# A change to a kernel

A Trainium2 kernel in raw Bass. Each change is traced through the code before it is run; then its result is given, and at the end why.

## The inputs

From the reference program:

~~~python
D_MODEL = 1024
BATCH = 1
SEQ = 256
DEPTH = 2
NORM_EPS = 1e-6
CONV_K = 4
ATTN_HEADS = 8
ATTN_HEAD_DIM = 64
ATTN_WIDTH = ATTN_HEADS * ATTN_HEAD_DIM
DILATED_PATTERNS = ((128, 1), (512, 4), (2048, 16))
ATTN_BLOCK = 128
LRU_WIDTH = D_MODEL // 2
LRU_BLOCKS = 8
LRU_C = 8.0
AB_IN = 3 * ATTN_WIDTH + 2 * LRU_WIDTH
DN_HEADS = 8
DN_HEAD_DIM = 128
DN_WIDTH = DN_HEADS * DN_HEAD_DIM
DN_CHUNK = 64
DN_IN = 4 * DN_WIDTH + 2 * DN_HEADS
XA_HEADS = 4
XA_HEAD_DIM = D_MODEL // XA_HEADS
N_MEM = 256
D_FF = ((8 * D_MODEL // 3 + 127) // 128) * 128
DEPTH_2 = 4
N_MIXERS = 3
CHUNK = 64
RET_HEADS = 4
RET_QK_DIM = D_MODEL // RET_HEADS
RET_V_DIM = 2 * D_MODEL // RET_HEADS
RET_IN = 2 * RET_HEADS * RET_QK_DIM + 2 * RET_HEADS * RET_V_DIM
ROPE_BASE = 10000.0
CONV_WIDTH = 31
GLA_HEADS = 4
GLA_K_DIM = D_MODEL // 2 // GLA_HEADS
GLA_V_DIM = D_MODEL // GLA_HEADS
GLA_IN = 2 * GLA_HEADS * GLA_K_DIM + 2 * GLA_HEADS * GLA_V_DIM
GLA_GATE_RANK = 16
D_FF_2 = 4 * D_MODEL
def setup_inputs(seed=0):
    out = dict(first_inputs(seed))
    for name, value in second_inputs(seed + 1).items():
        if name != "x":
            out[name + "_2"] = value
    return out
def setup_inputs(seed=0):
    import zlib
    import numpy as np
    out = dict(_drawn_inputs(seed))
    spreads = {}
    factors = {'xa_norm': 7.453,
     'xa_mem_norm': 4.996,
     'lru_b_a': 8.0,
     'lru_b_x': 8.0,
     'conv_ln_bias_2': 2.795,
     'ffn2_norm': 3.114,
     'dn_o_norm': 3.157}
    for name, (base, spread) in spreads.items():
        noise = np.random.default_rng([zlib.crc32(name.encode()), seed]).standard_normal(out[name].shape)
        drawn = base * np.exp(spread * noise) if base else spread * noise
        out[name] = jnp.asarray(drawn.astype(out[name].dtype))
    for name, factor in factors.items():
        out[name] = (out[name] * factor).astype(out[name].dtype)
    return out
~~~

## The kernel

This version passes the check below. Parts that the changes do not touch are left out, as marked.

~~~python
from contextlib import ExitStack
import numpy as np
import concourse.bass as bass
from concourse import mybir
NORM_EPS = 1e-6
OUTER = 3
def layout_columns():
    sizes = [("ffn1", 16), ("mix", 16), ("xa", 16), ("xam", 16), ("ffn2", 16), ("fin", 8),
             ("ng", 128), ("cbin", 16), ("cdw", 256), ("cbdw", 8), ("clg", 8), ("clb", 8), ("cbo", 8),
             ("lcw", 16), ("lcb", 4), ("lba", 4), ("lbx", 4), ("lam", 4), ("dcw", 96), ("don", 1),
             ("wab", 128), ("gw1", 256), ("gn", 2), ("alog", 8), ("dtb", 8), ("rdl", 16),
             ("eps", 1), ("invf", 1), ("ident", 128), ("i32", 32)]
# ... lines 13 to 20 left out
        self.block, self.turn, self.outer = block, turn, outer
# ... lines 22 to 33 left out
def stage_table():
# ... lines 35 to 56 left out
    table, block, turn = {}, 0, 0
    for name, kc, groups, width in rows:
        outer = 2 if name in ("c.o", "g.o", "xo0", "xo1", "r0.o", "r3.o") else OUTER if name in ("f1.0.in", "r0.q", "c.in", "g.qk", "r3.q") or name.endswith(".up") else 0
# ... lines 60 to 65 left out
        self.sem, self.value, self.given = sem, {}, 0
# ... lines 67 to 70 left out
    def give(self, key):
        self.given += 1
        assert self.value[key] == self.given, key
        return 1
class Tally:
    def __init__(self, sem):
        self.sem, self.n = sem, 0
# ... lines 78 to 80 left out
def build_program(nc, w, pk, cp, xT_in, mem_in, pos_in, out):
# ... lines 82 to 88 left out
    ST, NBLOCKS = stage_table()
# ... lines 90 to 93 left out
    with ctx:
        def sb(name, n, dt=F32):
            return ctx.enter_context(nc.sbuf_tensor(name, [128, n], dt))
        def sem(name):
            return ctx.enter_context(nc.semaphore(name))
# ... lines 99 to 102 left out
        with ExitStack() as names:
            WL = [names.enter_context(nc.sbuf_tensor(f"WL{i}", [128, 1024], F32R)) for i in range(NRAW)]
            names.enter_context(nc.sbuf_tensor("ROOM", [128, 16], F32))
# ... lines 106 to 115 left out
        RTK = RST[:, 256:258]
# ... lines 117 to 122 left out
        BK = [ctx.enter_context(nc.psum_tensor(f"B{i}", [128, 512], F32)) for i in range(8)]
# ... lines 124 to 143 left out
        s_hi, s_lo = sem("s_hi"), sem("s_lo")
# ... lines 145 to 147 left out
        NN = 25
        POST = [8] + list(range(10, NN, 2))
# ... lines 150 to 154 left out
        sq = Signal(sem("s_sq"), [(n, j) for n in range(NN) for j in ((0, 1, 2, "3a", "3b") if n in POST else range(4))])
        acc = Signal(sem("s_acc"), list(range(NN)))
        part_a = Signal(sem("s_part_a"), POST)
# ... lines 158 to 161 left out
        xn = Signal(sem("s_xn"), [(n, c) for n in POST for c in (range(8) if n < NN - 1 else range(0, 8, 2))])
# ... lines 163 to 175 left out
        gy = Signal(sem("s_gy"), [("dn", j) for j in range(4)] + [("r0", j) for j in range(4)]
                    + [("g", j) for j in range(4)] + [("r3", j) for j in range(4)])
        fin = Signal(sem("s_fin"), [("dn", 0), ("dn", 2)] + [("r0", j) for j in range(4)] + [("g", 0), ("g", 2)]
# ... lines 179 to 214 left out
        c_piv, c_pivot = Signal(sem("s_c_piv"), ["sum"]), Signal(sem("s_c_pivot"), ["p"])
        c_sums, c_mean, c_var, c_rstd = (Signal(sem(n), k) for n, k in (("s_c_sums", [1, 2]), ("s_c_mean", ["m"]), ("s_c_var", ["v"]),
                                                                        ("s_c_rstd", ["r"])))
        c_dev, c_sq = Signal(sem("s_c_dev"), [0]), Signal(sem("s_c_sq"), [0, 2, 4, 6, 7])
# ... lines 219 to 229 left out
        def tensor_program(p):
# ... lines 231 to 248 left out
            def evacuated(name, j, i=0):
                p.wait_ge(s_bank[ST[name].bank(j, i)], ST[name].used(j, i) + 1)
# ... lines 251 to 257 left out
            def multiply(st, j, k, xh, xl, lower=None):
                hi, lo, at = tile(st, j, k)
# ... lines 260 to 265 left out
                if lower is not None and k < 2 and j < 3 and st.outer == 3 and st.name not in ("f1.0.in", "r0.q"):
# ... lines 267 to 270 left out
                    if j == 2:
                        lower(0, k)
                        for j_ in range(3):
                            hi, _, at = tile(st, j_, k)
# ... lines 275 to 288 left out
                if lower is not None:
                    lower(j, k)
                for half in range(2):
                    o, ws = bk[:, cc(half)], slice(at + half * 128, at + half * 128 + 128)
                    mm(o, hi[:, ws], xh, k == 0 and half == 0, False)
                    mm(o, hi[:, ws], xl, False, False)
                    t = mm(o, lo[:, ws], xh, False, k == st.kc - 1)
                t.then_inc(s_block, 1)
            def third(o, hi, lo, ws, xh, xl, first, last):
                mm(o, hi[:, ws], xh, first, False)
                mm(o, hi[:, ws], xl, False, False)
                return mm(o, lo[:, ws], xh, False, last)
            late = []
            def multiply_apart(st, k, hi, lo, at, xh, xl):
                if k == 0:
                    p.wait_ge(s_bank[st.bank(3, 1)], st.used(3, 1))
                oa, ob = BK[st.bank(3, 0)][:, 0:256], BK[st.bank(3, 1)][:, 0:256]
                wa, wb = slice(at, at + 128), slice(at + 128, at + 256)
                a = third(oa, hi, lo, wa, xh, xl, k == 0, k == st.kc - 1)
                if k < st.kc - 4:
                    third(ob, hi, lo, wb, xh, xl, k == 0, False).then_inc(s_block, 1)
                    return
                late.append((ob, hi, lo, wb, xh, xl, False, k == st.kc - 1))
# ... lines 312 to 316 left out
            def multiply_tok(st, j, k, xh, xl):
                hi, lo, at = tile(st, j, k)
# ... lines 319 to 322 left out
                for tb in range(2):
                    o, ts = BK[st.bank(j, tb)][:, :], slice(tb * 128, (tb + 1) * 128)
                    mm(o, xh[:, ts], hi[:, ws], k == 0, False)
                    mm(o, xh[:, ts], lo[:, ws], False, False)
                    t = mm(o, xl[:, ts], hi[:, ws], False, k == st.kc - 1)
                t.then_inc(s_block, 2)
            def gemm(name, hi, lo, hoff=0, loff=0, lower=None):
                st = ST[name]
                for j, k in st.order:
                    yield j, k
                    xh, xl = hi[:, hoff + k * 256:hoff + (k + 1) * 256], lo[:, loff + k * 256:loff + (k + 1) * 256]
# ... lines 334 to 337 left out
            def added(n):
# ... lines 339 to 341 left out
                return mm(BK[7][:, 0:256], ONES[:, :], SQ[:, 0:256], True, n in PRE)
            def total(n):
                if n in PRE:
                    t = added(n)
                else:
                    added(n)
                    p.wait_ge(sq.sem, sq[n, "3b"])
                    t = mm(BK[7][:, 0:256], ONES[:, :], SQ[:, cc(7)], False, True)
                if n in TOK:
                    for tb in range(2):
                        t = mm(BK[7][:, 256 + tb:257 + tb], SQ[:, tb * 128:(tb + 1) * 128], ONES[:, 0:1])
                t.then_inc(s_sums, 1)
                if n in POST and n < NN - 1:
                    keep(5)
            def normed(name, n=None):
                st = ST[name]
                def lower(j, k):
# ... lines 359 to 365 stand in the diff
                            p.wait_ge(h_first.sem, h_first[n])
                        else:
                            p.wait_ge(h_hi.sem, h_hi[n, k])
                    yield j, k
            def through(blocks):
                for jk in blocks:
                    pass
            def to_x(name, hi, lo, signal, of, hoff=0, loff=0):
                for j, k in gemm(name, hi, lo, hoff, loff):
# ... lines 375 to 510 left out
            def deltanet():
# ... lines 512 to 638 left out
                def head_sums(j):
                    bk = small(("dns", j))
                    p.wait_ge(hsq.sem, hsq["dn", j])
# ... lines 642 to 680 left out
                for j, k in gemm("dn.o", R45, R45, 0, 2048):
                    if j == 0 and k % 2 == 0:
                        p.wait_ge(o_lo.sem, o_lo["dn", k // 2])
# ... lines 684 to 741 left out
            def conformer():
# ... lines 743 to 752 left out
                def pivot():
# ... lines 754 to 757 left out
                    mm(BK[7][:, 0:256], ONES[:, :], Cv[:, cc(1)], False, True).then_inc(c_piv.sem, c_piv.give("sum"))
                def sums():
                    p.wait_ge(c_add.sem, c_add["s"])
                    p.wait_ge(c_pivot.sem, c_pivot["p"])
# ... lines 762 to 769 left out
                    mm(BK[7][:, 0:256], ONES[:, :], Cv[:, cc(7)], False, True).then_inc(c_sums.sem, c_sums.give(1))
# ... lines 771 to 878 left out
            for layer in range(2):
                n = 4 * layer
                swiglu(f"f1.{layer}", n)
                (attn_lru, deltanet)[layer]()
                cross(layer, n + 2)
                swiglu(f"f2.{layer}", n + 3)
            total(8)
            for i in range(4):
                (lambda: retention(i), conformer, gla)[i % 3]()
# ... lines 888 to 894 stand in the diff
        def landed(name, j, k):
            last = k == ST[name].kc - 1
            if ST[name].outer and j < 3:
                return (0,) if last and j == 0 else (1,) if (j, k) == (2, 1) else (2,) if last and j == 2 else ()
            return (j,) if last else ()
        def ahead(name):
            st = ST[name]
            if name in ("ab.o", "dn.o"):
# ... lines 903 to 911 stand in the diff
            st = ST[name]
# ... lines 913 to 919 stand in the diff
        def last_gain(c):
            return pc("ng", 15 * 8 + c)
        def gains(name, base=0):
            return lambda c: pc(name, base + c)
        def vector_program(v):
            def lo(t):
                if t < NTILES:
                    v.wait_ge(s_hi, t + 1)
                    v.tensor_tensor(WL[t % NRAW][:, :], SL[t % NRAW][:, :], WH[t % NSPL][:, :].bitcast(F32),
                                    ALU.subtract).then_inc(s_lo, 1)
            def lo_part(part, needs, gives):
                v.wait_ge(needs, 1)
                v.tensor_tensor(WL[0][:, part], SL[0][:, part], WH[0][:, part].bitcast(F32), ALU.subtract).then_inc(gives, 1)
            def walk(name, n=None, skip=0):
                st = ST[name]
                for x, (j, k) in enumerate(st.order):
# ... lines 936 to 941 stand in the diff
            def walk_new(name, n, chunk):
                t = ST[name].block // 4 + 4
                if n == 0:
                    lo_part(slice(0, 256), s_hi_first, s_lo_first)
                    chunk(0)
                    lo_part(slice(256, 1024), s_hi, s_lo)
                    chunk(1)
                    for c in range(2, 8):
                        if c % 2 == 0:
                            lo(c // 2)
# ... lines 952 to 966 stand in the diff
                v.wait_ge(sq.sem, sq[n, j])
                if j > 1:
                    v.wait_ge(V.sem, V.n)
                v.tensor_tensor(SQ[:, 0:512], SQ[:, 0:512], SQ[:, hc(j)], ALU.add).then_inc(V.sem, V.up())
                if j == (2 if n in POST else 3):
                    v.wait_ge(V.sem, V.n)
                    t = v.tensor_tensor(SQ[:, 0:256], SQ[:, 0:256], SQ[:, 256:512], ALU.add)
                    if n in POST:
                        t.then_inc(V.sem, V.up())
                    else:
                        t.then_inc(acc.sem, acc.give(n))
# ... lines 978 to 981 left out
            def done(name, j):
                v.wait_ge(s_block, ST[name].done(j))
                b = ST[name].bank(j)
                return BK[b], s_bank[b]
            def evacuated(name, j):
                v.wait_ge(s_bank[ST[name].bank(j)], ST[name].used(j) + 1)
            def had(key):
                b, value, _ = took[key]
                v.wait_ge(s_small, value)
                return BK[b], s_bank[b]
# ... lines 992 to 1001 left out
            def out_group(name, j, k, n, scale, gain):
                if j >= 2 and k == (5 if ST[name].outer else 3):
                    add_squares(n, j - 1)
                for x in landed(name, j, k):
                    if name in APART and x == 3:
                        v.wait_ge(part_a.sem, part_a[n])
                        bk = ST[name].bank(3, 0)
                        v.scalar_tensor_tensor(X[:, cc(6)], BK[bk][:, 0:256], scale, X[:, cc(6)], ALU.mult, ALU.add).then_inc(s_bank[bk], 1)
                        add_part_a(n)
                        v.wait_ge(s_block, ST[name].done(3))
                        bk = ST[name].bank(3, 1)
                        v.scalar_tensor_tensor(X[:, cc(7)], BK[bk][:, 0:256], scale, X[:, cc(7)], ALU.mult, ALU.add).then_inc(s_bank[bk], 1)
                        continue
                    bk, free = done(name, x)
                    v.scalar_tensor_tensor(X[:, hc(x)], bk[:, :], scale, X[:, hc(x)], ALU.mult, ALU.add).then_inc(free, 1)
                    last = name in ("xo0", "xo1") and x == 3
                    if next_tile(name, x) is not None and not last:
                        lo(next_tile(name, x))
                    evacuated(name, x)
                    if gain is not None:
                        low(n, 2 * x, gain)
                        low(n, 2 * x + 1, gain)
                    if last:
                        lo(next_tile(name, x) - 1)
                        lo(next_tile(name, x))
            def add_to_x(name, n, scale, gain):
                for j, k in walk(name):
                    if name == "f1.1.out" and j == 0 and k in (6, 12):
                        v.memset(PG[4 + k // 12][:, :], 0.0).then_inc(V.sem, V.up())
                    out_group(name, j, k, n, scale, gain)
# ... lines 1032 to 1056 left out
                def chunk(c, t=None):
                    v.wait_ge(V.sem, V.n)
                    if c == 0 and gain is not None:
                        v.scalar_tensor_tensor(R67[:, cc(0)], Y8[:, cc(0)], gain(0), SQ[:, 1024:1280],
                                               ALU.mult, ALU.add).then_inc(h_first.sem, h_first.give(n + 1))
                    v.tensor_tensor(X[:, cc(c)], X[:, cc(c)], Y8[:, cc(c)], ALU.add).then_inc(xn.sem, xn.give((n, c)))
                    if c < 7:
                        scaled(c + 1)
                    if c == 0 and gain is not None:
                        v.wait_ge(h_first.sem, h_first[n + 1])
                        v.wait_ge(xn.sem, xn[n, 0])
                    if t is not None:
                        lo(t)
                    if gain is not None:
                        low(n + 1, c, gain)
# ... lines 1072 to 1088 left out
                def chunk(c, t=None):
                    if c < 7:
                        scaled(c + 1)
                    if t is not None:
                        lo(t)
                    low(9, c, gains("ng"))
# ... lines 1095 to 1319 left out
            def deltanet(gain):
# ... lines 1321 to 1537 left out
                def finish(j):
                    v.wait_ge(fin.sem, fin["dn", j // 2 * 2])
                    v.wait_ge(hz.sem, hz["dn", j])
                    for c in (2 * j, 2 * j + 1):
                        t = v.scalar_tensor_tensor(BIG[:, cc(c)], BIG[:, cc(c)], pc("don"), PG[8][:, cc(c)], ALU.mult, ALU.mult)
                    t.then_inc(gy.sem, gy.give(("dn", j)))
                def rest(j):
                    part_lo("dn", j, BIG[:, hc(j)]).then_inc(o_lo.sem, o_lo.give(("dn", j)))
# ... lines 1546 to 1704 left out
            def conformer(gain, chunk):
                sg, Cv, csq, pivot = PG[0], PG[1], PG[10], SQ[:, 512:768]
                SA, QA = SQ[:, 1024:1536], SQ[:, 1536:2048]
                def take(c):
                    bk, free = had(("ccv", c))
                    v.scalar_tensor_tensor(Cv[:, cc(c)], bk[:, 0:256], pc("cbdw", c), pivot, ALU.add, ALU.subtract).then_inc(free, 1)
                def less_pivot():
                    v.wait_ge(c_pivot.sem, c_pivot["p"])
                    v.tensor_tensor(r3(Cv[:, 0:512]), r3(Cv[:, 0:512]), wide(pivot, 2, 256), ALU.subtract).then_inc(c_dev.sem, c_dev.give(0))
                def add_up(d, a_, b_, signal=None):
                    t = v.tensor_tensor(d, a_, b_, ALU.add)
                    if signal is None:
# ... lines 1717 to 1720 left out
                def taken(c):
                    freed(("ccv", c - 1))
                    freed(("ccv", c))
                for j, k in walk_new("c.in", 13, chunk):
# ... lines 1725 to 1732 stand in the diff
                        c = x // 2
                        z = sg[:, c % 2 * 1024 + x % 2 * 512:c % 2 * 1024 + x % 2 * 512 + 512]
                        bk, free = done("c.in", x)
                        v.tensor_tensor(r3(z), r3(bk[:, :]), RB2, ALU.mult).then_inc(free, 1)
                        if x % 2:
                            evacuated("c.in", x)
                            v.wait_ge(c_sig.sem, c_sig[c])
                            for half in range(2):
# ... lines 1741 to 1746 stand in the diff
                v.wait_ge(c_dev.sem, c_dev[0])
                add_up(SA, Cv[:, hc(0)], Cv[:, hc(1)])
                take(4)
                v.wait_ge(c_sq.sem, c_sq[2])
# ... lines 1751 to 1790 left out
            def gla(gain, chunk):
# ... lines 1792 to 1871 left out
                for j, k in walk("g.r"):
# ... lines 1873 to 1891 left out
                        gate(2)
                        normalize(3)
                    if x == 30:
                        rest(2)
                    if k == 7:
# ... lines 1897 to 1902 stand in the diff
            v.memset(ONES[:, :], 1.0).then_inc(ones.sem, ones.give("ones"))
            v.wait_ge(s_x[0], 16)
            for layer in range(2):
                n = 4 * layer
                swiglu(f"f1.{layer}", n, gains("mix", 8 * layer), lambda c: low(0, c, first_gain))
                (attn_lru, deltanet)[layer](gains("xa", 8 * layer))
                cross(layer, n + 2, gains("ffn2", 8 * layer))
                swiglu(f"f2.{layer}", n + 3, gains("ffn1", 8) if layer == 0 else None)
# ... lines 1911 to 1919 left out
        def scalar_program(a):
            def hi(t):
                if t < NTILES:
                    a.wait_ge(s_w[t % NRAW], 16 * (t // NRAW + 1))
                    if t >= NSPL:
                        a.wait_ge(s_block, 4 * (t - NSPL + 1))
                    a.activation(WH[t % NSPL][:, :], SL[t % NRAW][:, :], ACT.Copy).then_inc(s_hi, 1)
            def hi_part(part, needs, gives):
                a.wait_ge(needs, 16)
                a.activation(WH[0][:, part], SL[0][:, part], ACT.Copy).then_inc(gives, 1)
            def walk(name, n=None, skip=0):
                st = ST[name]
                for x, (j, k) in enumerate(st.order):
# ... lines 1933 to 1940 stand in the diff
                if n == 0:
                    hi_part(slice(0, 256), s_w_first, s_hi_first)
                for c in range(8):
                    if n == 0 and c == 1:
                        hi_part(slice(256, 1024), s_w[0], s_hi)
                    if n == 0 and c and c % 2 == 0:
                        hi(c // 2)
# ... lines 1948 to 1957 stand in the diff
                    hi(t + 3)
                else:
                    hi(4)
                for x, (j, k) in enumerate(walk(name, n, 16 if n else 0)):
                    if n == 17 and x in (16, 20):
# ... lines 1963 to 1966 left out
            def done(name, j, i=0):
                a.wait_ge(s_block, ST[name].done(j))
                b = ST[name].bank(j, i)
                return BK[b], s_bank[b]
            def evacuated(name, j):
                a.wait_ge(s_bank[ST[name].bank(j)], ST[name].used(j) + 1)
            def had(key):
                b, value, _ = took[key]
                a.wait_ge(s_small, value)
                return BK[b], s_bank[b]
# ... lines 1977 to 1979 left out
            def root(n):
# ... lines 1981 to 1986 left out
                a.activation(RST[:, 0:to], BK[7][:, 0:to], ACT.Ln, bias=pc("eps"), scale=1.0 / 1024).then_inc(s_bank[7], 1)
                a.wait_ge(s_bank[7], n + 1)
                a.activation(RST[:, 0:to], RST[:, 0:to], ACT.Exp, scale=-0.5).then_inc(s_rst, 1)
            def square(n, j, src):
                a.activation(SQ[:, hc(j)], src, ACT.Square).then_inc(sq.sem, sq.give((n, j)))
            def high(n, c, gain):
                a.activation(R67[:, cc(c)], X[:, cc(c)], ACT.Copy, scale=gain(c)).then_inc(h_hi.sem, h_hi.give((n, c)))
            def whole(n, chunks, gain):
                for c in chunks:
                    a.activation(H[:, cc(c)], X[:, cc(c)], ACT.Copy, scale=gain(c)).then_inc(full.sem, full.give((n, c)))
            def add_to_x(name, n, gain):
                for j, k in walk(name):
                    if n == 8:
                        rotary(0, j, k)
                    for y in landed(name, j, k):
                        last = name in ("xo0", "xo1") and y == 3
                        if next_tile(name, y) is not None and not last:
                            hi(next_tile(name, y))
                        evacuated(name, y)
                        if gain is not None:
                            high(n, 2 * y, gain)
                            high(n, 2 * y + 1, gain)
                        if n == 8 and y == 3:
                            for x, part in enumerate(("3a", "3b")):
                                a.wait_ge(s_bank[ST[name].bank(3, x)], ST[name].used(3, x) + 1)
# ... lines 2012 to 2014 left out
                        if last:
                            hi(next_tile(name, y) - 1)
                            hi(next_tile(name, y))
# ... lines 2018 to 2023 left out
            def tok_to(name, j, dst, scaled):
                for tb in range(2):
                    bk, free = done(name, j, tb)
                    d = dst(tb)
                    if scaled:
                        a.activation(d, bk[:, :], ACT.Copy, scale=RTK[:, tb:tb + 1]).then_inc(free, 1)
                    else:
                        a.activation(d, bk[:, :], ACT.Copy).then_inc(free, 1)
            def copy_to(name, j, dst):
                bk, free = done(name, j)
                a.activation(dst[:, hc(j)], bk[:, :], ACT.Copy).then_inc(free, 1)
            def to_post(name, n, bias=None):
                for j, k in walk(name):
# ... lines 2037 to 2039 left out
                    if j == 3:
                        for x, part in enumerate(("3a", "3b")):
                            if x == 0:
                                a.wait_ge(part_a.sem, part_a[n])
                            else:
                                a.wait_ge(s_block, ST[name].done(3))
                            c, b = 6 + x, ST[name].bank(3, x)
                            if bias is None:
                                a.activation(SQ[:, cc(c)], BK[b][:, 0:256], ACT.Square).then_inc(sq.sem, sq.give((n, part)))
                                a.activation(Y8[:, cc(c)], BK[b][:, 0:256], ACT.Copy,
                                             scale=last_gain(c) if n == NN - 1 else 1.0).then_inc(s_bank[b], 1)
                            else:
                                a.activation(SQ[:, cc(c)], BK[b][:, 0:256], ACT.Square, bias=bias(c)).then_inc(sq.sem, sq.give((n, part)))
                                a.activation(Y8[:, cc(c)], BK[b][:, 0:256], ACT.Identity, bias=bias(c)).then_inc(s_bank[b], 1)
# ... lines 2054 to 2073 left out
                def chunk(c):
                    a.wait_ge(xn.sem, xn[n, c])
                    if c or n + 1 not in h_first.value:
                        high(n + 1, c, gain)
                return chunk
            def first_norm():
                def chunk(c):
                    if c in XCUT:
                        a.wait_ge(s_x[XCUT.index(c)], 16)
                    high(0, c, first_gain)
                return chunk
            def swiglu(f, n, gain, chunk=None):
                name = f + ".in"
                for j, k in (walk(name, n) if n else walk_new(name, n, chunk)):
                    if n == 0 and (j - 1, k) in MEM_PARTS:
                        mem_copy(MEM_PARTS.index((j - 1, k)))
                    for x in due(name, j, k, n > 0):
# ... lines 2091 to 2095 left out
                        else:
                            a.wait_ge(hid.sem, hid[f, u])
                            a.activation(RB[:, hc(u)], PG[10][:, u % 4 * 512:u % 4 * 512 + 512],
                                         ACT.Copy).then_inc(hid_hi.sem, hid_hi.give((f, u)))
                    if n == 0 and (j, k) == (21, 5):
                        bk, free = had("memsum")
                        a.activation(RT2[:, :], bk[:, 0:256], ACT.Sqrt, bias=pc("eps"), scale=1.0 / 1024).then_inc(free, 1)
                add_to_x(f + ".out", n + 1, gain)
            def mem_copy(x):
                tb, q = x // 2, x % 2
                bk, free = had(("mem", tb, q))
                a.activation(r3(MEM[:, :])[:, 4 * q:4 * q + 4, tb * 128:(tb + 1) * 128], q4(bk[:, :]),
                             ACT.Copy).then_inc(free, 1)
# ... lines 2109 to 2113 left out
            def mem_hi(layer, x, scratch, dst, at):
# ... lines 2115 to 2118 left out
                a.activation(dst[:, at + x * 512:at + x * 512 + 512], scratch[:, hc(x)],
                             ACT.Copy).then_inc(mp_hi.sem, mp_hi.give((layer, x)))
            def part_hi(of, x, src):
                a.activation(R45[:, hc(x)], src, ACT.Copy).then_inc(o_hi.sem, o_hi.give((of, x)))
            def attn_lru(gain):
# ... lines 2124 to 2136 left out
                a.activation(s0, s0, ACT.Exp, scale=-1.0).then_inc(ab_lam.sem, ab_lam.give("e"))
# ... lines 2138 to 2155 left out
                for par in range(2):
                    for part, (dst, do, dw) in enumerate(((PT0, 0, 256), (PT0, 128, 256), (PT1, 0, 128))):
                        bk, free = had(("pt", par, part))
                        d = dst[:, 4 * par * dw:(4 * par + 4) * dw].rearrange("p (n w) -> p n w", w=dw)[:, :, do:do + 128]
                        a.activation(d, q4(bk[:, :]), ACT.Copy).then_inc(free, 1)
                a.wait_ge(ab_rr.sem, ab_rr["r"])
                a.activation(AA, RR, ACT.Exp)
                a.activation(TH, RR, ACT.Tanh, scale=-1.0).then_inc(ab_th.sem, ab_th.give("t"))
# ... lines 2164 to 2180 left out
            def cross(layer, n, gain):
# ... lines 2182 to 2190 left out
                def weights(u):
                    bk, free = had(("xpt", layer, u))
                    a.activation(PT[:, :, u, :], r3(bk[:, :]), ACT.Copy).then_inc(free, 1)
# ... lines 2194 to 2216 left out
            def sd_of(key, dst, width, scale):
                bk, free = had(key)
                a.activation(dst, bk[:, 0:width], ACT.Copy, scale=scale).then_inc(free, 1)
            def inverse_root(sd, key):
                a.activation(sd, sd, ACT.Ln, bias=pc("eps")).then_inc(A.sem, A.up())
                a.wait_ge(A.sem, A.n)
                a.activation(sd, sd, ACT.Exp, scale=-0.5).then_inc(fin.sem, fin.give(key))
            def deltanet(gain):
# ... lines 2225 to 2232 left out
                def taps(g):
                    c, at = (8, 0, 16)[g // 4] + 2 * (g % 4), place(g)
                    evacuated(f"dn.{'kqv'[g // 4]}", g % 4)
                    for half in range(2):
                        t = a.activation(BIG[:, at + half * 256:at + half * 256 + 256], xp[g % 2][:, half, 3:259], ACT.Copy,
                                         scale=pc("dcw", (c + half) * 4 + 3))
# ... lines 2239 to 2248 left out
                def spread(g):
                    bk, free = had(("l2", g))
                    a.activation(PG[3][:, hc(g % 4)], bk[:, :], ACT.Copy).then_inc(free, 1)
# ... lines 2252 to 2259 left out
                def exp_sd(x):
                    for y in range(2):
                        s = PG[3][:, y * 1024:(y + 1) * 1024]
                        a.wait_ge(A.sem, A.n - 1 + y)
                        a.activation(s, s, ACT.Exp, scale=-0.5).then_inc(dn_sd.sem, dn_sd.give(HALVES[2 * x + y]))
# ... lines 2265 to 2271 left out
                def log_gates():
# ... lines 2273 to 2275 left out
                    a.activation(u_, u_, ACT.Exp, scale=-1.0).then_inc(A.sem, A.up())
# ... lines 2277 to 2279 left out
                def mem_high(c):
                    a.wait_ge(s_block, ST["dn.v"].at(3, c) + 1)
# ... lines 2282 to 2284 left out
                def output(q):
                    bk, free = had(("do", q))
                    a.activation(r3(BIG[:, 0:2048])[:, q % 2 * 4:q % 2 * 4 + 4, q // 2 * 128:q // 2 * 128 + 128],
                                 q4(bk[:, :]), ACT.Copy).then_inc(free, 1)
                def corner(r):
                    h = r % 2
                    bk, free = had((("dm", "dyt")[r // 2], 2, h))
                    if r < 2:
                        a.activation(M1[64:128, hc(h)], bk[64:128, :], ACT.Copy).then_inc(free, 1)
                    else:
                        a.activation(q4(YT[0:64, h * 1024:(h + 1) * 1024])[:, :, 64:128], r3(bk[0:64, :], 64), ACT.Copy,
                                     scale=-1.0).then_inc(free, 1)
                def solved(key, q, d):
                    bk, free = had((key, q))
                    a.activation(d[:, hc(q)], bk[:, :], ACT.Copy).then_inc(free, 1)
                def beside(x):
                    if x in (12, 127) or x % 8 == 0 and (8 < x < 72 or x > 96):
                        taps({12: 0, 127: 11}.get(x, x // 8 - (1 if x < 72 else 5)))
                    if x == 13:
                        a.wait_ge(s_rst, 6)
                        bk, free = had("dab")
                        for tb in range(2):
                            t = a.activation(AB[:, tb * 16:(tb + 1) * 16], bk[:, tb * 16:(tb + 1) * 16], ACT.Copy,
                                             scale=RTK[:, tb:tb + 1])
# ... lines 2309 to 2313 left out
                    if x == 20:
                        a.wait_ge(dn_g.sem, dn_g["g"])
                        a.activation(q4(PG[1][:, :]), AB[:, 32:48].unsqueeze(2).broadcast_to([128, 16, 128]),
                                     ACT.Copy).then_inc(dn_wide.sem, dn_wide.give("g"))
                    if x == 27:
                        bk, free = had("dgc")
                        a.activation(GC, bk[:, 0:16], ACT.Copy).then_inc(free, 1)
                    if 30 <= x < 34:
                        bk, free = had(("drw", x - 30))
                        a.activation(RW[:, hc(x - 30)], bk[:, :], ACT.Copy).then_inc(free, 1)
# ... lines 2324 to 2337 left out
                    if x in (59, 62, 63, 64):
                        q = (59, 62, 63, 64).index(x)
                        bk, free = had(("dlt", q))
                        a.activation(LT[:, hc(q)], bk[:, :], ACT.Copy).then_inc(free, 1)
# ... lines 2342 to 2360 left out
                def squared(hd):
                    a.activation(PG[9][:, hc(hd)], BIG[:, hc(hd)], ACT.Square).then_inc(hsq.sem, hsq.give(("dn", hd)))
# ... lines 2363 to 2404 left out
                def finished(j):
                    a.wait_ge(gy.sem, gy["dn", j])
# ... lines 2407 to 2421 left out
            def mlp(i, gain, chunk):
                n, f = 11 + 4 * i, f"m{i}"
                for j, k in walk_new(f + ".up", n, chunk):
                    for x in due(f + ".up", j, k, True):
                        a.wait_ge(hid.sem, hid[f, x])
                        a.activation(RB[:, hc(x)], PG[10][:, x % 4 * 512:x % 4 * 512 + 512],
                                     ACT.Copy).then_inc(hid_hi.sem, hid_hi.give((f, x)))
# ... lines 2429 to 2432 left out
            def rotary(i, j, k):
# ... lines 2434 to 2438 left out
                if j == 1 and k == 1:
# ... lines 2440 to 2442 left out
                    a.activation(LG[:, 0:8], LG[:, 0:8], ACT.Exp, scale=-1.0).then_inc(A.sem, A.up())
# ... lines 2444 to 2449 left out
            def retention(i, gain, chunk):
# ... lines 2451 to 2463 left out
                def finish(hd):
# ... lines 2465 to 2468 left out
                    for x in (2 * hd, 2 * hd + 1):
                        a.activation(R03[:, hc(x)], O[:, hc(x)], ACT.Copy).then_inc(o_hi.sem, o_hi.give((r, x)))
                for hd in range(4):
# ... lines 2472 to 2481 left out
                    for vp in range(2):
                        bk, free = had((r, "o", hd, vp))
                        a.activation(O[:, hc(2 * hd + vp)], bk[:, :], ACT.Copy).then_inc(free, 1)
# ... lines 2485 to 2498 left out
            def conformer(gain, chunk):
                sg, Cv, csq, pivot = PG[0], PG[1], PG[10], SQ[:, 512:768]
# ... lines 2501 to 2503 left out
                def square_of(c, n):
                    at = slice(c * 256, (c + n) * 256)
                    a.activation(csq[:, at], Cv[:, at], ACT.Square).then_inc(c_sq.sem, c_sq.give(c))
                for j, k in walk_new("c.in", 13, chunk):
                    for x in due("c.in", j, k, True):
                        c = x // 2
                        if x % 2 == 0:
                            evacuated("c.in", x)
                            for half in range(2):
# ... lines 2513 to 2526 stand in the diff
                    square_of(c, 2)
                logs()
                for c in (6, 7):
                    freed(("ccv", c))
                    square_of(c, 1)
                a.wait_ge(c_sums.sem, c_sums[1])
                a.activation(RT2[:, :], BK[7][:, 0:256], ACT.Copy, scale=1.0 / 1024)
                a.activation(SQ[:, 0:256], BK[7][:, 0:256], ACT.Square, scale=1.0 / 1024).then_inc(c_mean.sem, c_mean.give("m"))
# ... lines 2535 to 2537 left out
                a.activation(RST[:, 0:256], SQ[:, 256:512], ACT.Exp, scale=-0.5).then_inc(c_rstd.sem, c_rstd.give("r"))
                for c in range(8):
# ... lines 2540 to 2542 left out
                    a.activation(R45[:, cc(c)], Cv[:, cc(c)], ACT.Copy).then_inc(o_hi.sem, o_hi.give(("c", c)))
# ... lines 2544 to 2547 left out
            def gla(gain, chunk):
# ... lines 2549 to 2552 left out
                def logits(x):
                    bk, free = had(("gx", x))
                    a.activation(XL[:, hc(x)], bk[:, :], ACT.Relu, scale=-1.0)
                    a.activation(AB_[:, hc(x)], bk[:, :], ACT.Abs).then_inc(free, 1)
                def exps(d):
# ... lines 2558 to 2560 left out
                    a.activation(half, half, ACT.Exp, scale=-1.0).then_inc(A.sem, A.up())
# ... lines 2562 to 2565 left out
                def decays(d, hp):
                    bk, free = had(("gcu", d, hp))
                    at, end = d * 1024 + hp * 512, (63, 0)[d]
                    a.activation(KE[:, at:at + 512], bk[:, :], ACT.Exp, scale=1.0 / 16)
                    a.activation(FT[:, d * 16 + hp * 8:d * 16 + hp * 8 + 8].unsqueeze(2), bk[:, :].rearrange("p (n t) -> p n t", t=64)[:, :, end:end + 1],
                                 ACT.Exp, scale=-1.0 / 16)
                    a.activation(EC[:, at:at + 512], bk[:, :], ACT.Exp, scale=-1.0 / 16).then_inc(free, 1)
                def far(hp):
                    bk, free = had(("gd", hp))
                    a.activation(r3(PT[:, hp * 1024:(hp + 1) * 1024], 512)[:, :, 128:384], r3(bk[:, :]), ACT.Copy).then_inc(free, 1)
                def values(hd):
                    bk, free = had(("go", hd))
                    a.activation(PG[3][:, hc(hd)], bk[:, :], ACT.Square).then_inc(hsq.sem, hsq.give(("g", hd)))
                    a.activation(O[:, hc(hd)], bk[:, :], ACT.Copy).then_inc(free, 1)
# ... lines 2580 to 2601 left out
                for j, k in walk("g.r"):
# ... lines 2603 to 2618 left out
                    if x == 26:
                        high(0)
                    if x == 27:
                        high(1)
                    if x == 30:
# ... lines 2624 to 2629 stand in the diff
                return post_norm(18, gain)
            a.dma_start(XG[:, 0:272], xT_in[:, 0:272]).then_inc(s_x[0], 16)
            logs()
            chunk = first_norm()
            for layer in range(2):
                n = 4 * layer
                swiglu(f"f1.{layer}", n, gains("mix", 8 * layer), chunk)
                (attn_lru, deltanet)[layer](gains("xa", 8 * layer))
                cross(layer, n + 2, gains("ffn2", 8 * layer))
                swiglu(f"f2.{layer}", n + 3, gains("ffn1", 8) if layer == 0 else None)
# ... lines 2640 to 2648 left out
        def sync_program(s):
            T0, T1 = ST["dn.k"].block // 4, ST["c.in"].block // 4
# ... lines 2651 to 2700 left out
            again = {ST["f2.0.in"].block // 4 + 8: (1, "xo0"), ST["f2.1.in"].block // 4 + 8: (2, "xo1"),
                     ST["m1.up"].block // 4 + 8: (3, "r0.o"), ST["m2.up"].block // 4 + 8: (2, "g.o")}
            for t in range(NTILES):
                if t in again:
                    x, name = again[t]
                    s.wait_ge(s_block, ST[name].done(3))
# ... lines 2707 to 2752 left out
    for st in stage_table()[0].values():
# ... lines 2754 to 2879 left out
~~~

## The check

Each version is built for the chip and then run in the instruction-level simulator with its race detector on. The run must end, and the outputs must be finite and agree with the reference within bounds. A version can fail by a data race, a semaphore race, a deadlock, NaN or inf, wrong values, a read of memory that it has not written, or a refusal by the build. The simulator fills memory that was never written with NaN and refuses most reads of bytes that still belong to an earlier tile.

## Change 1, to the kernel above

~~~diff
--- before.py
+++ after.py
@@ -359,7 +359,7 @@
                     if j == 0:
                         p.wait_ge(h_lo.sem, h_lo[n, k])
                 for j, k in gemm(name, R67, R67, 0, 2048, None if n is None else lower):
-                    if n is not None and (j, k) == ((3, 2) if st.outer else (1, 4) if name[:2] == "f2" else (1, 0)):
+                    if n is not None and (j, k) == ((3, 3) if st.outer else (1, 4) if name[:2] == "f2" else (1, 2) if name == "dn.k" else (1, 0)):
                         total(n)
                     if n is not None and j == 0:
                         if k == 0 and n in h_first.value:
@@ -888,7 +888,7 @@
                 mlp(i)
         def due(name, j, k, late):
             if ST[name].outer:
-                return (0, 1, 2) if (j, k) == (3, 3) else (j,) if j > 2 and k == 7 else ()
+                return {(3, 3): (0,), (3, 5): (1,), (3, 7): (2, 3)}.get((j, k), (j,) if j > 3 and k == 7 else ())
             if k != ST[name].kc - 1 or (late and j == 0):
                 return ()
             return (0, 1) if late and j == 1 else (j,)
@@ -903,9 +903,15 @@
                 return (8, 16, 24)
             if name in ("xo0", "xo1"):
                 return (0, 4, 24, 28)
+            if name == "g.r":
+                return (28,)
             if name in APART:
                 return (4 * st.kc - 4,)
+            if st.outer == 3 and name != "f1.0.in":
+                return (20, 24)
             return (0,) if name in ("xq0", "xq1", "f2.0.in", "f2.1.in") else ()
+        def beyond(name, x):
+            return ({28: 20, 30: 24}[x],) if x in (28, 30) and ST[name].outer == 3 and name != "f1.0.in" else ()
         def behind(name):
             return 2 if name[0:2] in ("dn", "xv", "xk", "g.", "r0", "r3") and name[-1] not in "oqk" or name in ("dn.k", "dn.q", "xq0", "xq1") else 0
         def next_tile(name, j):
@@ -913,7 +919,7 @@
             b = st.done(j)
             early = name in ("ab.o", "dn.o") or name in ("xo0", "xo1") and j > 1
             return b // 4 + 4 if early else None
-        CONV_AT, PIVOT_AT = ((6, 2), (6, 7)), (7, 3)
+        CONV_AT, PIVOT_AT = ((6, 3), (7, 0)), (7, 7)
         MEM_PARTS = ((12, 0), (14, 0), (16, 0), (18, 0))
         def first_gain(c):
             return XG[:, c:c + 1]
@@ -936,6 +942,8 @@
                     b, x0 = st.block + x * st.width - behind(name), x - behind(name) // st.width
                     if b and b % 4 == 0 and x0 >= skip and x0 not in ahead(name):
                         lo(b // 4 + 4)
+                    for y in beyond(name, x):
+                        lo((st.block + y) // 4 + 4)
                     yield j, k
                     if n is not None and not st.outer and (j, k) == (0, 3):
                         add_squares(n, 3)
@@ -952,15 +960,15 @@
                         chunk(c)
                 else:
                     for c in range(8):
-                        chunk(c, t + c // 2 - 2 if c in (4, 6) or c == 2 and n - 1 in POST else None)
+                        chunk(c, t + c // 2 - 2 if c in (4, 6) or c == 3 and n - 1 in POST else None)
                     lo(t + 2)
                 add_squares(n, 1)
                 add_squares(n, 2)
+                if n == 0:
+                    lo(4)
+                add_squares(n, 3)
                 if n:
                     lo(t + 3)
-                else:
-                    lo(4)
-                add_squares(n, 3)
                 for j, k in walk(name, None, 16 if n else 0):
                     yield j, k
             def add_squares(n, j):
@@ -1725,8 +1733,6 @@
                     if (j, k) == (3, 1):
                         v.memset(HP3[:, :, 0:15], 0.0).then_inc(V.sem, V.up())
                         v.memset(HP3[:, :, 271:288], 0.0).then_inc(V.sem, V.up())
-                    if (j, k) == (7, 5):
-                        less_pivot()
                     for x in due("c.in", j, k, True):
                         if x == 0:
                             v.wait_ge(s_rst, 14)
@@ -1741,6 +1747,7 @@
                                 at = c % 2 * 1024 + half * 256
                                 v.scalar_tensor_tensor(HP3[:, 2 * c + half, 15:271], z[:, cc(half)], pc("cbin", 2 * c + half),
                                                        sg[:, at:at + 256], ALU.add, ALU.mult).then_inc(c_hp.sem, c_hp.give(2 * c + half))
+                less_pivot()
                 take(2)
                 take(3)
                 taken(3)
@@ -1897,6 +1904,7 @@
                         scaled_to("g.r", j, RG)
                 gate(3)
                 rest(3)
+                lo((ST["g.r"].block + 28) // 4 + 4)
                 for j, k in to_post("g.o", 18):
                     pass
                 return post_norm(18, 2, 1, gain)
@@ -1933,8 +1941,10 @@
                     b = st.block + x * st.width
                     if b and b % 4 == 0 and x >= skip and x not in ahead(name):
                         hi(b // 4 + 4)
+                    for y in beyond(name, x):
+                        hi((st.block + y) // 4 + 4)
                     yield j, k
-                    if n is not None and (j, k) == ((3, 2) if st.outer else (1, 3) if name[:2] == "f2" else (0, 7)):
+                    if n is not None and (j, k) == ((3, 2) if st.outer else (1, 3) if name[:2] == "f2" else (1, 1) if name == "dn.k" else (0, 7)):
                         root(n)
             def walk_new(name, n, chunk):
                 t = ST[name].block // 4 + 4
@@ -1948,10 +1958,10 @@
                     if n and (c in (4, 6) or c == 2 and n - 1 in POST):
                         hi(t + c // 2 - 2)
                     chunk(c)
+                if n:
+                    hi(t + 2)
                 square(n, 0, X[:, hc(0)])
                 square(n, 1, X[:, hc(1)])
-                if n:
-                    hi(t + 2)
                 square(n, 2, X[:, hc(2)])
                 square(n, 3, X[:, hc(3)])
                 if n:
@@ -2513,14 +2523,12 @@
                                 z = sg[:, c % 2 * 1024 + half * 256:c % 2 * 1024 + half * 256 + 256]
                                 t = a.activation(z, z, ACT.Sigmoid, bias=pc("cbin", 8 + 2 * c + half))
                             t.then_inc(c_sig.sem, c_sig.give(c))
-                    if (j, k) in ((6, 3), (7, 0)):
+                    if (j, k) in ((6, 6), (7, 4)):
                         take(j - 6)
-                    if (j, k) == (7, 4):
-                        a.wait_ge(c_piv.sem, c_piv["sum"])
-                        a.activation(pivot, BK[7][:, 0:256], ACT.Copy, scale=1.0 / 256).then_inc(c_pivot.sem, c_pivot.give("p"))
-                    if (j, k) == (7, 6):
-                        a.wait_ge(c_dev.sem, c_dev[0])
-                        square_of(0, 2)
+                a.wait_ge(c_piv.sem, c_piv["sum"])
+                a.activation(pivot, BK[7][:, 0:256], ACT.Copy, scale=1.0 / 256).then_inc(c_pivot.sem, c_pivot.give("p"))
+                a.wait_ge(c_dev.sem, c_dev[0])
+                square_of(0, 2)
                 for c in (2, 4):
                     freed(("ccv", c))
                     freed(("ccv", c + 1))
@@ -2624,6 +2632,7 @@
                         high(2)
                 silu(3)
                 high(3)
+                hi((ST["g.r"].block + 28) // 4 + 4)
                 logs()
                 for j, k in to_post("g.o", 18):
                     pass
~~~

### Trace

Step 1, the hunks in order.
- 359, tensor `normed`: `total(n)` moves from (3,2) to (3,3) for outer stages and to (1,2) for `dn.k`. Touches BK[7], SQ, s_sums.
- 888, `due`: (3,3) gives 0, (3,5) gives 1, (3,7) gives 2 and 3.
- 903, `ahead`/`beyond`: `g.r` skips 28. Stages with outer 3, except `f1.0.in`, skip 20 and 24; `beyond` maps x=28 to 20 and x=30 to 24. Touches WH, WL, SL, s_hi, s_lo.
- 913: later CONV_AT and PIVOT_AT.
- 936, vector walk: calls `lo` for `beyond`.
- 952, vector `walk_new`: tile t-1 at c=3 instead of c=2; `add_squares(n, 3)` before `lo(t + 3)`.
- 1725/1741, vector conformer: `less_pivot()` moves behind the walk.
- 1897, vector gla: `lo` of the skipped tile 28 after `rest(3)`.
- 1933, scalar walk: `hi` for `beyond`; `root` for `dn.k` at (1,1).
- 1948, scalar `walk_new`: `hi(t + 2)` before the first square.
- 2513, scalar conformer: takes at (6,6) and (7,4); pivot and `square_of(0, 2)` after the walk.
- 2624, scalar gla: `hi` of tile 28 after `high(3)`.

Step 2, `total`/`root`. `dn.k` with kc 8: (1,1) is x=9 and (1,2) is x=10. Does the scalar engine, reaching `root` after x=9, starve the tensor engine before its x=10? That block lies in tile B+2, where B = block/4; the walk requests tiles about four ahead, so tile B+2 is requested before the walk of this stage gets there. The old pair was (0,7) and (1,0), the same distance. No cycle appears here; some of the lines inside `root` that wait are left out.

Step 3, `walk_new`. c=3 gives 3//2 = 1, so tile t-1, the same number as c=2 gave. The vector order is t-1, t, t+1, t+2, t+3 and the scalar order is the same. At n=0 the vector sequence is `add_squares` 1, 2, `lo(4)`, `add_squares` 3, exactly the old one. For n>0 the scalar issues squares 2 and 3 before `hi(t+3)`, so putting `add_squares(n,3)` before `lo(t+3)` asks for nothing that lies behind that tile. These orders agree.

Step 4, the tile counters. Scalar: `hi(t)` ends in `.then_inc(s_hi, 1)`. Vector: `lo(t)` starts with `v.wait_ge(s_hi, t + 1)`. This is a count, so tile t is covered only if tiles are split in rising order. Does `beyond` keep the order? `c.in` and the `.up` stages have outer 3 in `stage_table`, as do `r0.q` and `r3.q`; behind() is 0 for them. `multiply` adds to s_block one per step in total, so width is 1, and `walk_new` covers 16 steps by tiles B+4 to B+7, which needs a block start divisible by 4.

Step 5, run by hand for such a stage.
- x=16: `hi(B+8)`; s_hi becomes B+9.
- x=20, 24: skipped, so B+9 and B+10 are not split.
- x=28: the ordinary condition comes first. 28 is not in (20, 24), so `hi((block+28)//4 + 4)` = `hi(B+11)`; only then does `beyond` give `hi(B+9)`. s_hi goes to B+10, then B+11.
- x=30: `hi(B+10)`; s_hi becomes B+12.
- The vector walk has the same order: at x=28 its first call is `lo(B+11)`, which waits for s_hi >= B+12.
So the vector engine cannot leave x=28 until the scalar engine has completed x=30's `hi(B+10)`. In the old order the values were B+10, B+11, B+12 for tiles B+9, B+10, B+11 and every wait matched.

Step 6: can the scalar engine get from x=28 to x=30 without the vector engine? Take `m0.up`. (3,5) is x = 24+5 = 29, where the new `due` gives (1,). The scalar line in `mlp` is `for x in due(f + ".up", j, k, True): a.wait_ge(hid.sem, hid[f, x])`, so it waits for hid[f,1]. The signal belongs to the vector engine's treatment of group 1; its body is among the left-out lines, but the scalar copy reads PG[10] produced for that group, and the vector walk meets group 1 only at its own x=29. At x=27 it had only group 0. The vector engine is held at x=28 by s_hi, the scalar at x=29 by hid: a cycle. Old `due` gave 0, 1, 2 together at x=27, before this point.

Step 7: could s_hi reach B+12 otherwise? Only `hi` and the one `hi_part(..., s_hi)` of tile 0 increment it, once per tile. Through x=29 the completed tiles are 0 to B+8, B+11 and B+9, which is B+11 increments. The wait misses by one. The ScalarE queue is strict FIFO as the Trainium skill's PSUM page says, so a later `hi(B+10)` cannot overtake the hid wait.

Step 8, the earlier `r0.q`. The same misorder occurs there. If its scalar body (left out) waits for the vector at x=29, the run stops there. If not, `lo(B+11)` raises s_lo to B+10 before `lo(B+9)` has written WL. A tensor wait counted by tile for B+9 would then pass with WL[(B+9) % NRAW] unordered, a possible race. The tensor's `tile` body is left out, so this remains second.

Step 9, `g.r`. Its tile 28 is skipped in both walks and split before the `g.o` walk on both sides, after `rest(3)` and `high(3)`. The order stays rising as far as printed.

Step 10, conformer. Scalar now does sum wait, pivot, c_dev wait, squares, all after the walk; vector does `less_pivot()` after its walk. c_pivot is given before c_dev is awaited, and c_dev needs only c_pivot, so that chain runs forward. PIVOT_AT (7,7) is still inside the tensor's stage.

Step 11, weighing. The tile order 28, 20, 24 against counters that assume rising tiles is fixed in program order. In the MLP it closes a cycle on any schedule: vector on s_hi, scalar on hid. A race reported in `r0.q` before that is the main rival. The forecast is that the run stops with engines waiting on each other.

Verdict before the run: it deadlocks (chance of passing: 8 in 100).

### Result

The version failed with a data race.

~~~text
RaceCondition: Single-core race (core 0)
READ(WL6) without proper synchronization with prior op WRITE(WL6) which is DVE instruction #1111, but this READ is only synchronized with DVE instructions through #1110.
Prior Instruction I-24957 : DVE TensorTensor wait:S[s_hi]>=406 out=[dt.float32r@WL6_set:[[1024, 128], [1, 1024]]] in=[dt.float32@SL6_set:[[1024, 128], [1, 1024]], dt.float32@WH0_set:[[1024, 128], [1, 1024]]] op=AluOpType.subtract  update:S[s_lo]++1
Current Instruction I-11186 :  PE Matmult out=[dt.float32@B3_set:[[512, 128], [1, 256]]] in=[dt.float32r@R67_set+1024:[[4096, 128], [1, 256]], dt.float32r@WL6_set:[[1024, 128], [1, 128]]] start_tensor_calc=False stop_tensor_calc=False tile_size=(128, 128) tile_position=(0, 0) 
~~~

## Trying a fix

Step 8 found this. `s_hi>=406` makes the write tile 405, B+9 with `r0.q` at B=396. `lo(B+11)`, likely DVE #1110, raises `s_lo` to 406 first, so PE's counted wait misses #1111's WL6 write. Tile 28 must follow tiles 20 and 24.

~~~diff
--- before.py
+++ after.py
@@ -909,8 +909,8 @@
                 return (4 * st.kc - 4,)
             if st.outer == 3 and name != "f1.0.in":
-                return (20, 24)
+                return (20, 24, 28)
             return (0,) if name in ("xq0", "xq1", "f2.0.in", "f2.1.in") else ()
         def beyond(name, x):
-            return ({28: 20, 30: 24}[x],) if x in (28, 30) and ST[name].outer == 3 and name != "f1.0.in" else ()
+            return {28: (20,), 30: (24, 28)}.get(x, ()) if ST[name].outer == 3 and name != "f1.0.in" else ()
         def behind(name):
             return 2 if name[0:2] in ("dn", "xv", "xk", "g.", "r0", "r3") and name[-1] not in "oqk" or name in ("dn.k", "dn.q", "xq0", "xq1") else 0
~~~

Both walks now split B+8 at x=16, B+9 at x=28, then B+10 and B+11 at x=30, so `s_hi` and `s_lo` again count rising tiles in every outer-3 stage. The MLP cycle goes too, since `lo(B+9)` no longer needs x=30. B+11 comes two steps later, but is first read at x=44. A fault in the moved conformer or `g.r` lines, hidden so far, remains the main risk. Chance of passing: 77 in 100.

The patched version passed the check.

The run confirms that the rising order removes the race; the patched version was not run on a chip. This cures the fault. It gives up splitting B+11 at x=28. Before the fix `lo(B+9)` needed x=30 only because `lo(B+11)` stood ahead of it on the vector engine. That the stage is `r0.q` rests on left-out rows, and the form of PE's counted wait on the left-out body of `tile`. The other hunks passed together; none was tested alone.

## Why change 1 failed

The rule comes from the code's counting: a wait for t + 1 covers tile t only if tile t is among the first t + 1 tiles split, and only a rising order gives this for every tile. Before the change the plain walk kept that order at x = 20, 24, 28.

A chip could be harmed too: the Trainium skill's architecture page says the engines run in parallel and synchronize only through semaphores, and calls unsynchronized access to one memory a real hazard.

The trace in hindsight. Step 5 found the misorder and step 8 stated the race. The error was the ranking in steps 8 and 11. The deadlock was placed first although it was argued from `m0.up`, whose scalar line waits `hid[f, x]`. `for i in range(4)` starts with `retention(i)`, so `r0.q` is reached before any `mlp`. For a stop in `r0.q` the trace had no quoted wait, only the supposition that its scalar body might wait for the vector engine at x = 29. Certainty in a later stage was weighed above a fault in an earlier one.

Step 4 also omitted `g.qk`, which has outer 3 and takes the same path. The arithmetic of steps 5 and 7 recounts correctly. The cycle of step 6 in `m0.up` was not run, since the checker stopped earlier. The patched version does not have it: the vector at x = 28 asks only for tile B+9, which the scalar issues at x = 28, before its wait at x = 29.

To carry over. When a change reorders tile work that is tracked by a counter (`wait_ge(s, t + 1)`), list the tile numbers in issue order and compare each count with the tile it is meant to cover. Where two faults follow, rank them by the first stage in program order that meets each.
